# Expert down-projection re-tiled: each w2 unit holds two contraction tiles by the full model width, with a new semaphore for the finished output halves

A Trainium2 kernel in raw Bass, reviewed for correctness before it was run.

## The reference

~~~python
import jax, jax.numpy as jnp
from jax import lax
import numpy as np
D_MODEL = 1024
BATCH = 1
SEQ = 256
DEPTH = 2
MLA_HEADS = 8
MLA_NOPE = 64
MLA_ROPE = 32
MLA_V = 64
Q_LORA = 384
KV_LORA = 256
DSA_HEADS = 8
DSA_HEAD_DIM = 64
IDX_HEADS = 8
IDX_DIM = 32
TOPK_MAX = 256
D_FF = 2816
N_EXPERTS = 8
TOP_K = 2
D_FF_EXPERT = 3584
ROPE_THETA = 10000.0
Q_BLOCK = 128
NORM_EPS = 1e-5
MAX_POS_OFFSET = 1024
ALPHA = (2 * DEPTH) ** 0.25
BETA = (8 * DEPTH) ** -0.25
N_DENSE = (DEPTH + 1) // 2
N_MOE = DEPTH // 2
IN_SIZES = (
    Q_LORA,
    KV_LORA,
    MLA_ROPE,
    DSA_HEADS * DSA_HEAD_DIM,
    DSA_HEADS * DSA_HEAD_DIM,
    DSA_HEADS * DSA_HEAD_DIM,
    IDX_HEADS * IDX_DIM,
    IDX_DIM,
    IDX_HEADS,
    2 * D_MODEL,
)
D_IN = sum(IN_SIZES)
kernel_name = "hybrid_mla_dsa_deepnorm_moe"
def layer_norm(x, g, b):
    xf = x.astype(jnp.float32)
    mu = jnp.mean(xf, axis=-1, keepdims=True)
    var = jnp.mean(jnp.square(xf - mu), axis=-1, keepdims=True)
    return ((xf - mu) * lax.rsqrt(var + NORM_EPS) * g.astype(jnp.float32) + b.astype(jnp.float32)).astype(x.dtype)
def rms_norm(x, g):
    xf = x.astype(jnp.float32)
    ms = jnp.mean(jnp.square(xf), axis=-1, keepdims=True)
    return (xf * lax.rsqrt(ms + NORM_EPS) * g.astype(jnp.float32)).astype(x.dtype)
def rope(x, pos):
    d = x.shape[-1]
    inv = jnp.power(ROPE_THETA, -jnp.arange(0, d, 2, dtype=jnp.float32) / d)
    ang = pos.astype(jnp.float32)[:, :, None, None] * inv
    c, s = jnp.cos(ang), jnp.sin(ang)
    xf = x.astype(jnp.float32)
    x1, x2 = xf[..., : d // 2], xf[..., d // 2:]
    return jnp.concatenate([x1 * c - x2 * s, x1 * s + x2 * c], axis=-1).astype(x.dtype)
def to_blocks(a):
    B, S = a.shape[:2]
    return jnp.moveaxis(a.reshape((B, S // Q_BLOCK, Q_BLOCK) + a.shape[2:]), 1, 0)
def from_blocks(a):
    nb, B, Q = a.shape[:3]
    return jnp.moveaxis(a, 0, 1).reshape((B, nb * Q) + a.shape[3:])
def split_cols(a):
    idx = np.cumsum(IN_SIZES)[:-1].tolist()
    return jnp.split(a, idx, axis=-1)
def dense_causal_attention(q, k, v):
    S = q.shape[1]
    scale = q.shape[-1] ** -0.5
    key_pos = jnp.arange(S)
    def block(args):
        qb, start = args
        q_pos = start + jnp.arange(Q_BLOCK)
        logits = jnp.einsum('bqhd,bkhd->bhqk', qb, k).astype(jnp.float32) * scale
        logits = jnp.where(key_pos[None, :] <= q_pos[:, None], logits, -jnp.inf)
        p = jax.nn.softmax(logits, axis=-1).astype(v.dtype)
        return jnp.einsum('bhqk,bkhd->bqhd', p, v)
    starts = jnp.arange(0, S, Q_BLOCK)
    return from_blocks(lax.map(block, (to_blocks(q), starts)))
def mla_branch(c_q, c_kv, k_r, pos, g_q, w_uq, g_kv, w_ukv):
    B, S, _ = c_q.shape
    q = (rms_norm(c_q, g_q) @ w_uq).reshape(B, S, MLA_HEADS, MLA_NOPE + MLA_ROPE)
    q = jnp.concatenate([q[..., :MLA_NOPE], rope(q[..., MLA_NOPE:], pos)], axis=-1)
    kv = (rms_norm(c_kv, g_kv) @ w_ukv).reshape(B, S, MLA_HEADS, MLA_NOPE + MLA_V)
    k_nope, v = kv[..., :MLA_NOPE], kv[..., MLA_NOPE:]
    k_rope = rope(k_r[:, :, None, :], pos)
    k = jnp.concatenate([k_nope, jnp.broadcast_to(k_rope, (B, S, MLA_HEADS, MLA_ROPE))], axis=-1)
    o = dense_causal_attention(q, k, v)
    return o.reshape(B, S, MLA_HEADS * MLA_V)
def dsa_branch(q, k, v, q_i, k_i, w_i, pos):
    B, S, _ = q.shape
    n_sel = min(TOPK_MAX, S // 4)
    scale = DSA_HEAD_DIM ** -0.5
    q = rope(q.reshape(B, S, DSA_HEADS, DSA_HEAD_DIM), pos)
    k = rope(k.reshape(B, S, DSA_HEADS, DSA_HEAD_DIM), pos)
    v = v.reshape(B, S, DSA_HEADS, DSA_HEAD_DIM)
    q_i = rope(q_i.reshape(B, S, IDX_HEADS, IDX_DIM), pos)
    k_i = rope(k_i[:, :, None, :], pos)[:, :, 0, :]
    w_i = w_i * ((IDX_HEADS * IDX_DIM) ** -0.5)
    key_pos = jnp.arange(S)
    gather = jax.vmap(lambda a, ix: a[ix])
    def block(args):
        qb, qib, wib, start = args
        q_pos = start + jnp.arange(Q_BLOCK)
        dots = jnp.einsum('bqhd,bsd->bqhs', qib, k_i).astype(jnp.float32)
        score = jnp.einsum('bqh,bqhs->bqs', wib.astype(jnp.float32), jax.nn.relu(dots))
        score = jnp.where(key_pos[None, :] <= q_pos[:, None], score, -jnp.inf)
        _, idx = lax.top_k(score, n_sel)
        valid = idx <= q_pos[None, :, None]
        k_sel = gather(k, idx)
        v_sel = gather(v, idx)
        logits = jnp.einsum('bqhd,bqnhd->bqhn', qb, k_sel).astype(jnp.float32) * scale
        logits = jnp.where(valid[:, :, None, :], logits, -jnp.inf)
        p = jax.nn.softmax(logits, axis=-1).astype(v.dtype)
        return jnp.einsum('bqhn,bqnhd->bqhd', p, v_sel)
    starts = jnp.arange(0, S, Q_BLOCK)
    o = from_blocks(lax.map(block, (to_blocks(q), to_blocks(q_i), to_blocks(w_i), starts)))
    return o.reshape(B, S, DSA_HEADS * DSA_HEAD_DIM)
def mixer_sublayer(x, pos, w_in, g_q, w_uq, g_kv, w_ukv, w_o_mla, w_o_dsa, w_out):
    c_q, c_kv, k_r, dq, dk, dv, iq, ik, iw, gates = split_cols(x @ w_in)
    y_a = mla_branch(c_q, c_kv, k_r, pos, g_q, w_uq, g_kv, w_ukv) @ w_o_mla
    y_b = dsa_branch(dq, dk, dv, iq, ik, iw, pos) @ w_o_dsa
    g = jax.nn.sigmoid(gates.astype(jnp.float32)).astype(x.dtype)
    merged = g[..., :D_MODEL] * y_a + g[..., D_MODEL:] * y_b
    return merged @ w_out
def swiglu(x, w1, w3, w2):
    return (jax.nn.silu(x @ w1) * (x @ w3)) @ w2
def moe_ffn(x, w_router, w1, w3, w2):
    B, S, D = x.shape
    t = x.reshape(B * S, D)
    logits = (t @ w_router).astype(jnp.float32)
    top_val, top_idx = lax.top_k(logits, TOP_K)
    top_w = jax.nn.softmax(top_val, axis=-1)
    comb = jnp.sum(jax.nn.one_hot(top_idx, N_EXPERTS, dtype=jnp.float32) * top_w[..., None], axis=1)
    comb = comb.astype(t.dtype)
    y = jnp.zeros_like(t)
    for e in range(N_EXPERTS):
        y = y + comb[:, e:e + 1] * swiglu(t, w1[e], w3[e], w2[e])
    return y.reshape(B, S, D)
def setup_inputs(seed: int = 0) -> dict:
    key = jax.random.key(seed)
    ks = jax.random.split(key, 24)
    def nrm(k, shape, fan_in, s=1.0):
        return jax.random.normal(k, shape, jnp.float32) * (s * fan_in ** -0.5)
    def gain(k, shape):
        return 1.0 + 0.01 * jax.random.normal(k, shape, jnp.float32)
    x = jax.random.normal(ks[0], (BATCH, SEQ, D_MODEL), jnp.float32)
    offset = jax.random.randint(ks[1], (BATCH, 1), 0, MAX_POS_OFFSET, dtype=jnp.int32)
    positions = offset + jnp.arange(SEQ, dtype=jnp.int32)[None, :]
    return {
        "x": x,
        "positions": positions,
        "w_in": nrm(ks[2], (DEPTH, D_MODEL, D_IN), D_MODEL),
        "mla_q_norm": gain(ks[3], (DEPTH, Q_LORA)),
        "w_uq": nrm(ks[4], (DEPTH, Q_LORA, MLA_HEADS * (MLA_NOPE + MLA_ROPE)), Q_LORA),
        "mla_kv_norm": gain(ks[5], (DEPTH, KV_LORA)),
        "w_ukv": nrm(ks[6], (DEPTH, KV_LORA, MLA_HEADS * (MLA_NOPE + MLA_V)), KV_LORA),
        "w_o_mla": nrm(ks[7], (DEPTH, MLA_HEADS * MLA_V, D_MODEL), MLA_HEADS * MLA_V, BETA),
        "w_o_dsa": nrm(ks[8], (DEPTH, DSA_HEADS * DSA_HEAD_DIM, D_MODEL), DSA_HEADS * DSA_HEAD_DIM, BETA),
        "w_out": nrm(ks[9], (DEPTH, D_MODEL, D_MODEL), D_MODEL, BETA),
        "ln1_g": gain(ks[10], (DEPTH, D_MODEL)),
        "ln1_b": 0.01 * jax.random.normal(ks[11], (DEPTH, D_MODEL), jnp.float32),
        "ln2_g": gain(ks[12], (DEPTH, D_MODEL)),
        "ln2_b": 0.01 * jax.random.normal(ks[13], (DEPTH, D_MODEL), jnp.float32),
        "dense_w1": nrm(ks[14], (N_DENSE, D_MODEL, D_FF), D_MODEL),
        "dense_w3": nrm(ks[15], (N_DENSE, D_MODEL, D_FF), D_MODEL),
        "dense_w2": nrm(ks[16], (N_DENSE, D_FF, D_MODEL), D_FF, BETA),
        "moe_router": nrm(ks[17], (N_MOE, D_MODEL, N_EXPERTS), D_MODEL),
        "moe_w1": nrm(ks[18], (N_MOE, N_EXPERTS, D_MODEL, D_FF_EXPERT), D_MODEL),
        "moe_w3": nrm(ks[19], (N_MOE, N_EXPERTS, D_MODEL, D_FF_EXPERT), D_MODEL),
        "moe_w2": nrm(ks[20], (N_MOE, N_EXPERTS, D_FF_EXPERT, D_MODEL), D_FF_EXPERT, BETA),
    }
def reference(x, positions, w_in, mla_q_norm, w_uq, mla_kv_norm, w_ukv, w_o_mla, w_o_dsa, w_out,
              ln1_g, ln1_b, ln2_g, ln2_b, dense_w1, dense_w3, dense_w2,
              moe_router, moe_w1, moe_w3, moe_w2):
    for l in range(DEPTH):
        h = mixer_sublayer(x, positions, w_in[l], mla_q_norm[l], w_uq[l], mla_kv_norm[l], w_ukv[l],
                           w_o_mla[l], w_o_dsa[l], w_out[l])
        x = layer_norm(ALPHA * x + h, ln1_g[l], ln1_b[l])
        if l % 2 == 0:
            f = swiglu(x, dense_w1[l // 2], dense_w3[l // 2], dense_w2[l // 2])
        else:
            f = moe_ffn(x, moe_router[l // 2], moe_w1[l // 2], moe_w3[l // 2], moe_w2[l // 2])
        x = layer_norm(ALPHA * x + f, ln2_g[l], ln2_b[l])
    return x
_drawn_inputs = setup_inputs
def setup_inputs(seed=0):
    import zlib
    import numpy as np
    out = dict(_drawn_inputs(seed))
    spreads = {}
    factors = {'mla_q_norm': 8.0, 'mla_kv_norm': 8.0, 'ln1_g': 2.971, 'ln2_g': 2.952, 'ln2_b': 3.467}
    for name, (base, spread) in spreads.items():
        noise = np.random.default_rng([zlib.crc32(name.encode()), seed]).standard_normal(out[name].shape)
        drawn = base * np.exp(spread * noise) if base else spread * noise
        out[name] = __import__('jax').numpy.asarray(drawn.astype(out[name].dtype))
    for name, factor in factors.items():
        out[name] = (out[name] * factor).astype(out[name].dtype)
    return out
~~~

## The kernel before

This version passed the check below.

Parts that the change does not touch are left out, as marked.

~~~python
from contextlib import ExitStack
import concourse.bass as bass
from concourse import mybir
ALU = mybir.AluOpType
ACT = mybir.ActivationFunctionType
F32 = mybir.dt.float32
F32R = mybir.dt.float32r
I32 = mybir.dt.int32
AX_X = mybir.AxisListType.X
P = 128
D = 1024
SEQ = 256
T = SEQ // P
DEPTH = 2
KD = D // P
HEADS = 8
NOPE, ROPE, VDIM = 64, 32, 64
QK = NOPE + ROPE
Q_LORA, KV_LORA = 384, 256
DH = 64
IDX_HEADS, IDX_DIM = 8, 32
N_SEL = min(256, SEQ // 4)
D_FF = 2816
EXPERTS = 8
D_FFE = 3584
EPS = 1e-5
ALPHA = (2 * DEPTH) ** 0.25
THETA = 10000.0
C_Q = 0
C_KV = C_Q + Q_LORA
C_KR = C_KV + KV_LORA
C_DQ = C_KR + ROPE
C_DK = C_DQ + HEADS * DH
C_DV = C_DK + HEADS * DH
C_IQ = C_DV + HEADS * DH
C_IK = C_IQ + IDX_HEADS * IDX_DIM
C_IW = C_IK + IDX_DIM
C_GA = C_IW + IDX_HEADS
C_GB = C_GA + D
D_IN = C_GB + D
W = 512
STARTS = sorted(range(0, D_IN, W), key=lambda c: not c <= C_IQ < c + W)
CHUNKS = [(c, min(W, D_IN - c)) for c in STARTS]
NCH = len(CHUNKS)
assert STARTS[0] + W >= C_GA
ATT = 1 + sum(c < C_GA for c in STARTS[1:])
# ... lines 47 to 49 left out
DENSE = [(0, D_FF % W)] + [(c, W) for c in range(D_FF % W, D_FF, W)]
NG = D_FFE // W
CAP = P
MASKED = -1e30
TAKEN = -3e38
FLOOR = -3.2e38
SCATTER = ((2, 3), (4, 5))
FIRST_JOB = (0, 0)
PAIR_BANKS = (7, 2, 3, 7)
CREDIT = 1
UNUSED = 3e38
ROUND = 1.5 * 2 ** 23
TWO_PI = 6.283185307179586
HALF_PI = TWO_PI / 4
PI_F = 3.1415925
RQ = ROPE // 2
RD = DH // 2
NF = RQ + RD
UNIT = 4 * W
RAW = 7
SPLIT = 3
HEAD, REST = 0, 1
DG = len(DENSE)
PER_DENSE = 6 * DG
# ... lines 74 to 83 left out
MIXER = len(mixer_units(0))
LAYER = MIXER + PER_DENSE
STREAM = mixer_units(0) + ffn_units(DG) + mixer_units(1)
JOB = ffn_units(NG)
FIRST = len(STREAM)
PER_JOB = len(JOB)
HALVES = NCH + 2
EARLY = [FIRST + SPLIT - 1 + RAW + i for i in range(6)]
# ... lines 92 to 101 left out
def build(nc, a, out):
    ctx = ExitStack()
    with ctx:
        def sb(name, shape, dt=F32):
            return ctx.enter_context(nc.sbuf_tensor(name, shape, dt))
        def sem(name):
            return ctx.enter_context(nc.semaphore(name))
# ... lines 109 to 130 left out
        NSM, NPT = 4, 3
# ... lines 132 to 205 left out
        bank = [ctx.enter_context(nc.psum_tensor(f"bank{i}", [P, W], F32)) for i in range(8)]
        landed = [sem(f"landed{i}") for i in range(RAW)]
        landed_early = [sem(f"landed_early{i}") for i in range(len(EARLY))]
        heads_made, rests_made = sem("unit_heads_made"), sem("unit_rests_made")
        x_in, x_in2, first_in, first_head, first_rest = (sem(n) for n in ("x_first_half_in", "x_second_half_in", "first_unit_tail_in", "first_unit_front_head", "first_unit_front_rest"))
        small_in, router_in, lnp_in, out_done = (sem(n) for n in ("small_in", "router_in", "lnp_in", "out_done"))
        half_mm, w2_tile, ya_mm, w1_half, w3_half = (sem(n) for n in ("first_halves_mm", "w2_first_tile_mm", "mla_branch_mm", "w1_first_half_mm", "w3_first_half_mm"))
        c_rest, o_rest, m_rest, x_rest, h_rest, gat_rest, wr_ready = (
            sem(n) for n in ("latents_rest", "heads_rest", "merged_rest", "x_rest", "hidden_rest", "gathered_rest", "router_split"))
        consts = sem("consts_ready")
        sin_in, trig_done, tables = sem("sin_in_ready"), sem("trig_done"), sem("rope_tables_ready")
        proj_mm, proj_ev, gates, dq_roped = sem("proj_mm"), sem("proj_evacuated"), sem("gates_ready"), sem("dsa_q_roped")
        idx_roped, dsa_roped, qm_roped = (sem(n) for n in ("idx_roped", "dsa_roped", "qm_roped"))
        idx_tr, idx_ev, dots_mm, relu_ev, scored, selected = (
            sem(n) for n in ("idx_turned", "idx_evacuated", "dots_mm", "relu_ready", "head_scored", "keys_selected"))
        sq_done, ms_ready, rms_ready, lat_norm, c_tr, c_ev = (
            sem(n) for n in ("squares_summed", "mean_square_ready", "rms_ready", "latents_normed", "latents_turned", "latents_evacuated"))
        uq_mm, uq_ev, ukv_mm, ukv_ev, kr_put = (sem(n) for n in ("uq_mm", "uq_evacuated", "ukv_mm", "ukv_evacuated", "key_rope_placed"))
        dsa_tr, dsa_ev, mq_tr, mq_ev, mk_tr, mk_ev = (
            sem(n) for n in ("dsa_turned", "dsa_evacuated", "mla_q_turned", "mla_q_evacuated", "mla_k_turned", "mla_k_evacuated"))
        qk_mm, row_max, probs, p_tr, p_ev, pv_mm, o_ev = (
            sem(n) for n in ("qk_mm", "row_max_ready", "probs_ready", "probs_turned", "probs_evacuated", "pv_mm", "heads_normed"))
        o_tr, oT_ev, y_mm, merged, m_tr, m_ev, out_mm = (
            sem(n) for n in ("heads_turned", "heads_evacuated", "branches_mm", "merged", "merged_turned", "merged_evacuated", "out_mm"))
        ln_var, ln_rstd, ln_done, x_tr, x_ev = (sem(n) for n in ("ln_variance", "ln_rstd", "ln_done", "x_turned", "x_evacuated"))
        w1_mm, w3_mm, silu_ev, hid_ev, h_tr, h_ev, w2_mm = (
            sem(n) for n in ("w1_mm", "w3_mm", "silu_ready", "hidden_ready", "hidden_turned", "hidden_evacuated", "w2_mm"))
        route_mm, chosen, exp_in, exp_done, pos_mm, placed, routed = (
            sem(n) for n in ("router_mm", "experts_chosen", "router_exp_in", "router_exp_done", "positions_mm", "places_ready", "routed"))
        slot_ids, pos_put, comb_put, pick_put = (sem(n) for n in ("slot_ids_ready", "expert_places_ready", "expert_weights_ready", "pick_ready"))
        pair_put, x_head_made, x_rest_made = (sem(n) for n in ("pair_pick_ready", "x_parts_head", "x_parts_rest"))
        gat_mm, gat_ev, comb_tr, comb_ev, oe_ev, oe_rest, sc_mm, y_add = (
            sem(n) for n in ("gather_mm", "gather_evacuated", "pick_turned", "pick_turn_evacuated", "expert_out_ready", "expert_out_rest", "scatter_mm", "y_added"))
        pool_passed = sem("pool_passed_wait")
        y_stat, dve_passed = sem("expert_sum_statistics"), sem("dve_passed_wait")
        dve_step, act_step, pool_step = sem("dve_step"), sem("act_step"), sem("pool_step")
        def number(unit):
            return STREAM.index(unit)
        def used_up(unit):
            kind = unit[0]
            if kind in ("w1", "w3"):
                full, half = (w1_mm, w1_half) if kind == "w1" else (w3_mm, w3_half)
                return (full, T * (unit[1] + 1)) if unit[2] else (half, unit[1] + 1)
            if kind == "w2":
                return w2_mm, 2 * unit[1] + unit[2] + 1
            l = unit[1]
            if kind == "in":
                return (proj_mm, T * NCH * l + T * (unit[2] + 1)) if unit[3] else (half_mm, HALVES * l + unit[2] + 1)
            if kind == "out":
                return (out_mm, 4 * l + 2 * (T - 1) + unit[2] + 1) if unit[3] else (half_mm, HALVES * l + NCH + unit[2] + 1)
            if kind == "uq":
                return uq_mm, 4 * l + 2 * (unit[2] + 1)
            if kind == "ukv":
                return ukv_mm, 4 * (l + 1)
            return (ya_mm, 2 * l + unit[2] + 1) if kind == "oa" else (y_mm, 4 * l + 2 * (unit[2] + 1))
        def job_used_up(j, m):
            kind, g, half = JOB[m]
            past = 0 if m >= 0 else NG
            if kind == "w2":
                return w2_mm, nth(2 * NG, j, 2 * (DG - past) + 2 * g + half + 1)
            if half:
                return (w1_mm if kind == "w1" else w3_mm), nth(NG, j, T * DG - past + g + 1)
            return (w1_half if kind == "w1" else w3_half), nth(NG, j, DG - past + g + 1)
        def by_k(w, c, n, k0, k):
            return w[k0 * P:(k0 + k) * P, c:c + n].rearrange("(k p) n -> p k n", p=P)
        def source(unit):
            kind = unit[0]
            if kind == "in":
                c, n = CHUNKS[unit[2]]
                return by_k(a["w_in"][unit[1]], c, n, 4 * unit[3], 4), 4, n
            if kind == "out":
                return by_k(a["w_out"][unit[1]], unit[2] * W, W, 4 * unit[3], 4), 4, W
            if kind == "uq":
                return by_k(a["w_uq"][unit[1]], unit[2] * 384, 384, 0, 3), 3, 384
            if kind == "ukv":
                return by_k(a["w_ukv"][unit[1]], 0, 2 * W, 0, 2), 2, 2 * W
            if kind in ("oa", "ob"):
                return by_k(a[{"oa": "w_o_mla", "ob": "w_o_dsa"}[kind]][unit[1]], unit[2] * W, W, 0, 4), 4, W
            c, n = DENSE[unit[1]]
            if kind == "w2":
                return by_k(a["dense_w2"][0], unit[2] * W, W, c // P, n // P), n // P, W
            return by_k(a["dense_" + kind][0], c, n, 4 * unit[2], 4), 4, n
        def shape_of(n):
            return source(STREAM[n])[1:] if n < FIRST else (4, W)
        def as_weights(view, k, n):
            return view[:, 0:k * n].rearrange("p (k n) -> p k n", k=k)
        def is_early(n, j):
            return j is FIRST_JOB and n in EARLY
        def ring_turn(n, j):
            return n if j is FIRST_JOB and n < EARLY[0] else n - len(EARLY)
        def landing(n, j):
            return early[EARLY.index(n)] if is_early(n, j) else raw[:, ring_turn(n, j) % RAW, :]
        def slot_before(n, j):
# ... lines 299 to 304 left out
        def gate(l, h, t, b):
            return proj[:, t, (C_GB if b else C_GA) + h * W:(C_GB if b else C_GA) + (h + 1) * W], 8 * l + 4 * b + 2 * h + t + 1
        def halves(n, k, cols):
            return [as_weights(split[:, n % SPLIT, i, :], k, cols) for i in (HEAD, REST)]
        def x_no(k, t, h):
# ... lines 310 to 314 left out
        def make_head(act, n):
            k, cols = shape_of(n)
            act.wait_ge(landed[n % RAW], 16 * (n // RAW + 1))
            if n >= SPLIT:
                act.wait_ge(*used_up(STREAM[n - SPLIT]))
            act.copy(split[:, n % SPLIT, HEAD, 0:k * cols], raw[:, n % RAW, 0:k * cols]).then_inc(heads_made, 1)
        def make_rest(dve, n):
            k, cols = shape_of(n)
            dve.wait_ge(heads_made, n + 1)
            dve.tensor_tensor(split[:, n % SPLIT, REST, 0:k * cols], raw[:, n % RAW, 0:k * cols],
                              split[:, n % SPLIT, HEAD, 0:k * cols].bitcast(F32), ALU.subtract).then_inc(rests_made, 1)
        def job_head(act, j, m):
            n = FIRST + m
# ... lines 328 to 332 left out
            act.wait_ge(*job_used_up(j, m - SPLIT))
            act.copy(split[:, n % SPLIT, HEAD, :], landing(n, j)[:, :]).then_inc(heads_made, 1)
        def job_rest(dve, j, m):
            n = FIRST + m
            dve.wait_ge(heads_made, nth(PER_JOB, j, n + 1))
            dve.tensor_tensor(split[:, n % SPLIT, REST, :], landing(n, j)[:, :],
                              split[:, n % SPLIT, HEAD, :].bitcast(F32), ALU.subtract).then_inc(rests_made, 1)
        block = ctx.enter_context(nc.Block())
# ... lines 341 to 350 left out
        def all_jobs(eng, job):
            job(FIRST_JOB, "first")
            for j in range(1, EXPERTS - 1):
                job((j, 0), "odd" if j % 2 else "even")
            job((EXPERTS - 1, 0), "last")
            return crowded_experts(eng, lambda j, e: job(j, "extra"))
        OWN_GATHER, OWN_SCATTER, PAIR_GATHER = ("first", "extra"), ("last", "extra"), ("first", "even")
        def job_ahead(j):
# ... lines 359 to 365 left out
        def by_slot(b):
            return b[:, :].rearrange("p (k s) -> p k s", k=2)
        def small_loads(sp):
            sp.dma_start(posi[:, :], a["positions"].rearrange("o (t p) -> p (o t)", p=P), allow_slow_non_contiguous=True).then_inc(small_in, 16)
            sp.dma_start(invf[:, :], a["inv_freq"].partition_broadcast(P)).then_inc(small_in, 16)
            for l in range(DEPTH):
                sp.dma_start(gcol[:, l, 0:3], a["mla_q_norm"][l].rearrange("(k p) -> p k", p=P), allow_slow_non_contiguous=True).then_inc(small_in, 16)
                sp.dma_start(gcol[:, l, 3:5], a["mla_kv_norm"][l].rearrange("(k p) -> p k", p=P), allow_slow_non_contiguous=True).then_inc(small_in, 16)
        @block.sync
        def _(sp):
            x_src = a["x"][0].rearrange("(t p) d -> p t d", p=P)
            sp.dma_start(x[:, :, 0:W], x_src[:, :, 0:W]).then_inc(x_in, 16)
            src, k, cols = source(STREAM[0])
            for i, done in enumerate((landed[0], first_in)):
                sp.dma_start(as_weights(raw[:, 0, :], k, cols)[:, 2 * i:2 * i + 2, :], src[:, 2 * i:2 * i + 2, :]).then_inc(done, 16)
            sp.dma_start(x[:, :, W:D], x_src[:, :, W:D]).then_inc(x_in2, 16)
            for n, unit in enumerate(STREAM):
                if n == 0:
                    continue
                if n >= RAW:
                    sp.wait_ge(rests_made, n - RAW + 1)
                src, k, cols = source(unit)
                sp.dma_start(as_weights(raw[:, n % RAW, :], k, cols), src).then_inc(landed[n % RAW], 16)
                if n == SPLIT:
                    small_loads(sp)
            last_use = [(y_mm, 4 * DEPTH)] * 3 + [(m_tr, 4 * DEPTH)] + [(route_mm, 1)] * 2
            def expert_stream(j, e):
                for m, (kind, g, half) in enumerate(JOB):
                    n = FIRST + m
                    w = a["moe_" + kind][0][e]
                    src = by_k(w, half * W, W, 4 * g, 4) if kind == "w2" else by_k(w, g * W, W, 4 * half, 4)
                    if is_early(n, j):
                        sp.wait_ge(*last_use[EARLY.index(n)])
                        done = landed_early[EARLY.index(n)]
                    else:
                        sp.wait_ge(rests_made, nth(PER_JOB, j, slot_before(n, j) + 1))
                        done = landed[ring_turn(n, j) % RAW]
                    sp.dma_start(as_weights(landing(n, j), 4, W), src).then_inc(done, 16)
            expert_stream(FIRST_JOB, 0)
            for e in range(1, EXPERTS):
                expert_stream((e, 0), e)
            crowded_experts(sp, expert_stream)
            for t in range(T):
                for h in range(2):
                    at = slice(h * W, (h + 1) * W)
                    sp.wait_ge(ln_done, 2 * T * (2 * DEPTH - 1) + 2 * t + h + 1)
                    sp.dma_start(out[0, t * P:(t + 1) * P, at], x[:, t, at]).then_inc(out_done, 16)
            sp.wait_ge(out_done, 2 * T * 16)
        def slot_constants(pool):
            pool.wait_ge(merged, 4 * DEPTH)
            pool.memset(r_list[:, :, EXPERTS:16], UNUSED).then_inc(slot_ids, 1)
            pool.memset(ones[:, :], 1.0).then_inc(slot_ids, 1)
            pool.wait_ge(slot_ids, 2)
            pool.affine_select(out=before[:, :], in_=ones[:, :], compare_op=ALU.is_gt, fill=0.0,
                               base=0, pattern=[[1, P]], channel_multiplier=-1).then_inc(slot_ids, 1)
            pool.iota(slot_no[:, :], pattern=[[1, 2 * CAP]], base=1, channel_multiplier=0,
                      allow_small_or_imprecise_dtypes=True).then_inc(slot_ids, 1)
            pool.wait_ge(slot_ids, 4)
        def pool_experts(pool):
            pool.wait_ge(placed, 1)
            def weights_of(j, e):
                pool.wait_ge(y_add, nth(4, j, CREDIT))
                pool.tensor_copy(cur[:, 2:4], r_comb[:, :, bass.ds(e, 1)].rearrange("p t n -> p (t n)")).then_inc(comb_put, 1)
            def pair_picks(j, e):
                pool.tensor_copy(pair_pos.rearrange("p (t n) -> p t n", t=T), pos_of[:, :, bass.ds(e, 2)]).then_inc(pos_put, 2)
                pool.wait_ge(pos_put, nth(1, j, 2))
                pool.sem_inc(pool_passed, 1)
                for half in range(2):
                    for t in range(T):
# ... lines 435 to 437 left out
            def extra_pick(j, e):
                pool.wait_ge(comb_tr, nth(1, j, CREDIT))
                pool.tensor_copy(cur[:, 0:2], r_pos[:, :, bass.ds(e, 1)].rearrange("p t n -> p (t n)")).then_inc(pos_put, 1)
                pool.wait_ge(pos_put, nth(1, j, 1))
                pool.sem_inc(pool_passed, 1)
                for t in range(T):
                    ins = pool.tensor_scalar(pick[:, t, :], slot_no[:, CAP:2 * CAP], cur[:, t:t + 1], None, ALU.is_equal)
# ... lines 445 to 454 left out
        def _(pool):
# ... lines 456 to 461 left out
            step(pool.affine_select(out=ident[:, :], in_=ident[:, :], compare_op=ALU.not_equal, fill=1.0,
                                    base=0, pattern=[[-1, P]], channel_multiplier=1))
            pool.sem_inc(consts, 1)
            step(pool.memset(causal[:, :, :], 0.0))
            step(pool.memset(expo[:, :], -0.5))
            for t in range(T):
                step(pool.affine_select(out=causal[:, t, :], in_=causal[:, t, :], compare_op=ALU.is_ge, fill=MASKED,
                                        base=t * P, pattern=[[-1, SEQ]], channel_multiplier=1))
            pool.sem_inc(consts, 1)
            for l in range(DEPTH):
                for t in range(T):
# ... lines 473 to 494 left out
        def hT_of(g):
            return hT_odd if g % 2 else hT
        def dense_turn_bank(g, t):
            return bank[2 * t + (0 if g else 5)]
        def slots_of(g):
            return slice(g % 2 * CAP, (g % 2 + 1) * CAP)
        def act_dense(act):
# ... lines 502 to 508 left out
                    act.activation(silu[:, t, 0:n], bank[2 * t][:, 0:n], ACT.Silu).then_inc(silu_ev, 1)
            def turned(g):
                k = DENSE[g][1] // P
                for t in range(T):
                    act.wait_ge(h_tr, T * g + t + 1)
                    act.copy(hT_of(g)[:, HEAD, 0:k, t * P:(t + 1) * P], blocks(dense_turn_bank(g, t), k)).then_inc(h_ev, 1)
            for m, (kind, g, half) in enumerate(ffn_units(DG)):
                if (kind, half) == ("w1", 1):
                    silus(g)
                if (kind, half) == ("w2", 0) and g + 1 < DG:
                    turned(g + 1)
                if (kind, g, half) == ("w1", 1, 0):
                    turned(0)
                if m < PER_DENSE - 1:
                    make_head(act, MIXER + m + SPLIT)
        def router_weights(act):
            act.wait_ge(slot_ids, 4)
            act.dma_start(wr[:, :].rearrange("p (k e) -> p k e", k=KD), a["moe_router"][0].rearrange("(k p) e -> p k e", p=P)).then_inc(router_in, 16)
            act.wait_ge(router_in, 16)
            act.copy(wrs[:, HEAD, :], wr[:, :]).then_inc(wr_ready, 1)
        def act_experts(act):
            act.wait_ge(exp_in, 1)
            act.activation(r_exp, r_exp, ACT.Exp).then_inc(exp_done, 1)
            def expert_out(j, h):
                act.wait_ge(w2_mm, nth(2 * NG, j, 2 * (DG + NG) - 1 + h))
                act.wait_ge(sc_mm, nth(4, j, CREDIT))
                act.copy(oe[:, HEAD, h * W:(h + 1) * W], bank[4 + h][:, :]).then_inc(oe_ev, 1)
            def job(j, kind):
                def turned(g):
                    act.wait_ge(h_tr, nth(NG, j, T * DG + g + 1))
                    act.copy(hT[:, HEAD, :, slots_of(g)], blocks(bank[6], 4)).then_inc(h_ev, 1)
                def pair_head(r):
                    act.wait_ge(gat_mm, CREDIT + pair_gathered(j, r))
                    act.copy(xe_pair[:, HEAD, 2 * r:2 * r + 2, :], by_slot(bank[PAIR_BANKS[r]])).then_inc(gat_ev, 1)
                if kind != "first":
                    for h in range(2):
                        job_head(act, j, h)
                        if kind != "extra":
                            expert_out(job_ahead(j), h)
                if kind in OWN_GATHER:
                    for h in range(2):
                        act.wait_ge(gat_mm, CREDIT + own_gathered(j, kind, h))
                        act.copy(xeT[:, HEAD, 4 * h:4 * h + 4, :], blocks(bank[6 + h], 4)).then_inc(gat_ev, 1)
                if kind != "first":
                    job_head(act, j, 2)
                for m, (w, g, half) in enumerate(JOB):
                    up_end = (w, half) == ("w1", 1)
                    if up_end:
                        act.wait_ge(w1_mm, nth(NG, j, T * DG + g + 1))
                        act.wait_ge(hid_ev, nth(NG, j, T * DG + max(g - 1, 0)))
                        act.activation(silu[:, g % 2, :], bank[2 * (g % 2)][:, :], ACT.Silu).then_inc(silu_ev, 1)
                    if (w, g, half) == ("w2", NG - 2, 0):
                        turned(NG - 1)
                    if m + SPLIT < PER_JOB:
                        job_head(act, j, m + SPLIT)
                    if up_end and g:
                        turned(g - 1)
                    if (w, g, half) == ("w2", 1, 1):
                        act.wait_ge(comb_tr, nth(1, j, 1 + CREDIT))
                        act.wait_ge(sc_mm, nth(4, j, CREDIT))
                        act.copy(pickT[:, :], bank[7][:, 0:SEQ]).then_inc(comb_ev, 1)
                    if kind == "first" and (w, g, half) == ("w2", 2, 0):
                        act.wait_ge(rests_made, EARLY[0] + 1)
                        act.copy(x_parts[HEAD][:, :, :], x[:, :, :]).then_inc(x_head_made, 1)
                    if kind in PAIR_GATHER and (w, g, half) == ("w3", NG - 1, 1):
                        act.wait_ge(w3_mm, nth(NG, j, T * DG + NG))
                        pair_head(0)
                        pair_head(1)
                    if kind in PAIR_GATHER and (w, g, half) == ("w2", NG - 2, 0):
                        pair_head(2)
                        pair_head(3)
                if kind in OWN_SCATTER:
                    for h in range(2):
                        expert_out(j, h)
            act.sem_inc(comb_ev, CREDIT)
            act.sem_inc(oe_ev, CREDIT)
            all_jobs(act, job)
        @block.scalar
        def _(act):
# ... lines 588 to 607 left out
            for l in range(DEPTH):
# ... lines 609 to 759 left out
                else:
                    act_experts(act)
        def rest_of(dve, dst, src, done):
            return dve.tensor_tensor(dst[REST], src, dst[HEAD].bitcast(F32), ALU.subtract).then_inc(done, 1)
        def dve_dense(dve, step, layer_norm, add_residual):
            def hidden(g):
# ... lines 766 to 787 left out
            def w2_half(t, h):
                dve.wait_ge(w2_mm if t else w2_tile, 2 * DG - 1 + h)
                add_residual(t, h, 4 + 2 * t + h)
            layer_norm(1, x, w2_half, 2)
        def dve_experts(dve, step):
# ... lines 793 to 817 left out
            E = EXPERTS
# ... lines 819 to 853 left out
            def job(j, kind):
# ... lines 855 to 875 left out
                def turned(g):
                    dve.wait_ge(h_ev, nth(NG, j, T * DG + g + 1))
                    rest_of(dve, [hT[:, i, :, slots_of(g)] for i in (HEAD, REST)], blocks(bank[6], 4), h_rest)
                for m, (w, g, half) in enumerate(JOB):
# ... lines 880 to 910 left out
            extra = all_jobs(dve, job)
            dve.wait_ge(y_stat, 4 * extra + 4)
            dve.sem_inc(dve_passed, 1)
        @block.vector
        def _(dve):
# ... lines 916 to 946 left out
            def rope(v, t, heads, d, tab, done=None):
                h2 = d // 2
                c_ = tab[:, t, 0:1, :].to_broadcast([P, heads, d])
                A = ropeA[:, 0:heads * d].rearrange("p (h d) -> p h d", h=heads)
                B = ropeB[:, 0:heads * d].rearrange("p (h d) -> p h d", h=heads)
# ... lines 952 to 957 left out
                else:
                    ins.then_inc(done[0], 1)
                    dve.wait_ge(done[0], done[1])
            def rest_x(k, t, h):
                dve.wait_ge(x_ev, x_no(k, t, h))
# ... lines 963 to 966 left out
            def heads_of(v, heads):
                return v.rearrange("p (h d) -> p h d", h=heads)
            def half_stats(src, t, h):
                step(dve.bn_stats(stat[:, t, h, :], src[:, t, h * W:(h + 1) * W]))
            def layer_norm(k, src, add, turned=None, between=None):
                def variance(t):
                    step(dve.bn_aggr(mv[:, t, :], stat[:, t, :, :].rearrange("p a b -> p (a b)")))
# ... lines 974 to 1013 left out
                for h in range(2):
                    rest_x(turned, 1, h)
            def first_piece_rest(i, ready, done):
                dve.wait_ge(ready, 1)
                unit_raw, unit_head, unit_rest = (first_pieces(v)[i] for v in (raw[:, 0, :], split[:, 0, HEAD, :], split[:, 0, REST, :]))
                dve.tensor_tensor(unit_rest, unit_raw, unit_head.bitcast(F32), ALU.subtract).then_inc(done, 1)
            rest_x(0, 0, 0)
            first_piece_rest(0, first_head, first_rest)
# ... lines 1022 to 1029 left out
            for l in range(DEPTH):
# ... lines 1031 to 1092 left out
                R = N_SEL // 8
# ... lines 1094 to 1116 left out
                for t in range(T):
                    for h in range(2):
                        dve.wait_ge(ukv_mm, 4 * l + 2 * t + h + 1)
                        src = bank[2 * t + h][:, :].rearrange("p (h d) -> p h d", h=4)
                        dve.tensor_copy(heads_of(km[:, t, :], HEADS)[:, 4 * h:4 * h + 4, 0:NOPE], src[:, :, 0:NOPE])
                        dve.tensor_copy(heads_of(vm[:, t, :], HEADS)[:, 4 * h:4 * h + 4, :], src[:, :, NOPE:P]).then_inc(ukv_ev, 1)
                    dve.tensor_copy(heads_of(km[:, t, :], HEADS)[:, :, NOPE:QK],
                                    proj[:, t:t + 1, C_KR:C_DQ].to_broadcast([P, HEADS, ROPE])).then_inc(kr_put, 1)
# ... lines 1125 to 1223 left out
                else:
# ... lines 1225 to 1229 left out
                    layer_norm(3, y, None)
        def product(pe, out_, act_, w, first, last):
            pe.matmul(out_, act_[REST], w[HEAD], start=first, stop=False)
            pe.matmul(out_, act_[HEAD], w[HEAD], start=False, stop=False)
# ... lines 1234 to 1236 left out
        def x_at(k, t):
            return [xT[:, i, k, t * P:(t + 1) * P] for i in (HEAD, REST)]
        def cols(w, k, c0=0, n=None):
            return [v[:, k, c0:(c0 + n if n else None)] for v in w]
        def pe_mixer(pe, l, tp, turn_x, turn_half, x_split):
# ... lines 1242 to 1473 left out
        def pe_dense(pe, tp, turn_x, x_split):
# ... lines 1475 to 1482 left out
            for m, t in [(m, t) for m in range(last) for t in range(T)] + [(last + h, t) for t in range(T) for h in range(2)]:
# ... lines 1484 to 1494 left out
                if kind == "w2":
                    pe.wait_ge(h_rest, T * (g + 1))
                    for i in range(n_hid // P):
                        ins = product(pe, bank[4 + 2 * t + half][:, :], [hT_of(g)[:, s_, i, t * P:(t + 1) * P] for s_ in (HEAD, REST)],
                                      cols(w, i), g == 0 and i == 0, g == DG - 1 and i == n_hid // P - 1)
                    ins.then_inc(w2_mm if t else w2_tile, 1)
                    if t == T - 1 and half == 0 and g + 1 < DG:
                        turn(g + 1)
# ... lines 1503 to 1515 left out
        def pe_experts(pe, tp, turn_x, x_split):
# ... lines 1517 to 1536 left out
            E = EXPERTS
# ... lines 1538 to 1543 left out
            keep_warm(pe, 3, 2)
            def scatter(j, h):
                if h == 0:
                    pe.wait_ge(comb_ev, nth(1, j, 1 + CREDIT))
# ... lines 1548 to 1552 left out
            def own_gather(j, kind):
                pe.wait_ge(pick_put, 1 if kind == "first" else nth(1, j, 2 - EXPERTS))
                pe.wait_ge(h_rest, nth(NG, j, T * DG))
                pe.wait_ge(comb_ev, nth(1, j, CREDIT))
                for h in range(2):
# ... lines 1558 to 1578 left out
            def job(j, kind):
                g0 = T * DG
                slots = pair_half(kind)
                if kind in OWN_GATHER:
# ... lines 1583 to 1585 left out
                else:
                    x_of, picked = xe_pair[:, :, :, slots], pair_pick[:, :, slots].bitcast(F32)
                    pe.wait_ge(gat_rest, nth(2, j, 2 if kind == "even" else 4))
                def turn(g):
                    pe.wait_ge(hid_ev, nth(NG, j, g0 + g + 1))
                    pe.wait_ge(h_rest, nth(NG, j, g0 + g))
                    for i in range(4):
                        ins = tp(bank[6][:, i * P:(i + 1) * P], hid[:, g % 2, i * P:(i + 1) * P])
                    ins.then_inc(h_tr, 1)
                for m, (kind_w, g, half) in enumerate(JOB):
                    n = FIRST + m
                    w = halves(n, 4, W)
                    if kind_w == "w2":
                        if half == 0:
                            pe.wait_ge(h_rest, nth(NG, j, g0 + g + 1))
                        if (g, half) == (0, 0):
                            pe.wait_ge(y_add, nth(4, j, CREDIT))
                    elif half == 0:
                        if (kind_w, g) == ("w1", 1) and kind != "first":
                            pe.wait_ge(y_add, nth(4, j, CREDIT - 2))
                        elif g >= 2:
                            pe.wait_ge(hid_ev, nth(NG, j, g0 + g - 1))
                    pe.wait_ge(rests_made, nth(PER_JOB, j, n + 1))
                    if kind_w == "w2":
                        for i in range(4):
                            if kind == "last" and (g, half, i) == (NG - 1, 1, 3):
                                scatter(j, 0)
                            ins = product(pe, bank[4 + half][:, :], [hT[:, s_, i, slots_of(g)] for s_ in (HEAD, REST)], cols(w, i),
                                          g == 0 and i == 0, g == NG - 1 and i == 3)
                        ins.then_inc(w2_mm, 1)
                    else:
                        full, first_half, b1 = (w1_mm, w1_half, 0) if kind_w == "w1" else (w3_mm, w3_half, 1)
                        for i in range(4):
                            ins = product(pe, bank[2 * (g % 2) + b1][:, :], [x_of[:, s_, 4 * half + i, :] for s_ in (HEAD, REST)],
                                          cols(w, i), half == 0 and i == 0, half == 1 and i == 3)
                        ins.then_inc(full if half else first_half, 1)
                    if (kind_w, half) == ("w1", 1) and g:
                        turn(g - 1)
                    if kind in ("odd", "even", "last") and (kind_w, g) == ("w1", 0):
                        scatter(job_ahead(j), half)
                    if (kind_w, g, half) == ("w2", 1, 1):
                        for t in range(T):
                            ins = tp(bank[7][:, t * P:(t + 1) * P], picked[:, t, :])
                        ins.then_inc(comb_tr, 1)
                    if (kind_w, g, half) == ("w2", NG - 2, 0):
                        turn(NG - 1)
                    if kind in PAIR_GATHER:
                        if (kind_w, g, half) == ("w3", NG - 1, 0):
                            gather_pair(j, 0)
                        if (kind_w, g, half) == ("w3", NG - 1, 1):
                            gather_pair(j, 1)
                            gather_pair(j, 2)
                        if (kind_w, g, half) == ("w2", NG - 2, 0):
                            gather_pair(j, 3)
                if kind == "extra":
                    scatter(j, 0)
                if kind in OWN_SCATTER:
                    scatter(j, 1)
            for ready in (gat_mm, comb_tr, sc_mm):
                pe.sem_inc(ready, CREDIT)
            all_jobs(pe, job)
        def keep_warm(pe, b, n):
            for _ in range(n):
                pe.matmul(bank[b][:, 0:P], ident[:, :], ident[:, :], start=True, stop=True)
        @block.tensor
        def _(pe):
            def tp(dst, src):
                return pe.transpose(dst, src, ident[:, :])
            def turn_half(k, t, h):
                if k:
                    pe.wait_ge(ln_done, 2 * T * (k - 1) + 2 * t + h + 1)
                for i in range(4):
                    ins = tp(x_bank(k, t, h)[:, i * P:(i + 1) * P], x[:, t, (4 * h + i) * P:(4 * h + i + 1) * P])
                ins.then_inc(x_tr, 1)
            def turn_x(k, t):
                for h in range(2):
                    turn_half(k, t, h)
            def x_split(k, t, h):
                pe.wait_ge(x_rest, x_no(k, t, h))
            pe.wait_ge(consts, 1)
            for l in range(DEPTH):
                pe_mixer(pe, l, tp, turn_x, turn_half, x_split)
# ... lines 1668 to 1671 left out
_INS = ["x", "positions", "w_in", "mla_q_norm", "w_uq", "mla_kv_norm", "w_ukv", "w_o_mla", "w_o_dsa", "w_out",
        "ln1_g", "ln1_b", "ln2_g", "ln2_b", "dense_w1", "dense_w3", "dense_w2", "moe_router", "moe_w1", "moe_w3", "moe_w2"]
def kernel(**inputs):
# ... lines 1675 to 1682 left out
    for name, v in given.items():
        arrays[name + "_dram"] = v
        a[name] = nc.dram_tensor(name + "_dram", v.shape, mybir.dt.from_np(v.dtype), kind="ExternalInput").ap()
    out = nc.dram_tensor("out_dram", (1, SEQ, D), F32, kind="ExternalOutput").ap()
# ... lines 1687 to 1690 left out
~~~

## The change

Each expert `w2` unit used to be four contraction tiles by one 512-column half of the output. It now holds two contraction tiles by all 1024 columns, so weight rows are loaded as full contiguous rows and each unit feeds both accumulators, `bank[4]` and `bank[5]`. Both output halves now finish in the last unit, so a new semaphore `expert_mm` tells the Scalar engine when each half may be evacuated. `w2_mm` keeps one count per unit for recycling the split-weight slots, and the own-scatter jobs issue both scatters after the last unit.

~~~diff
--- before.py
+++ after.py
@@ -236,8 +236,9 @@
         pair_put, x_head_made, x_rest_made = (sem(n) for n in ("pair_pick_ready", "x_parts_head", "x_parts_rest"))
         gat_mm, gat_ev, comb_tr, comb_ev, oe_ev, oe_rest, sc_mm, y_add = (
             sem(n) for n in ("gather_mm", "gather_evacuated", "pick_turned", "pick_turn_evacuated", "expert_out_ready", "expert_out_rest", "scatter_mm", "y_added"))
         pool_passed = sem("pool_passed_wait")
+        expert_mm = sem("expert_out_half_mm")
         y_stat, dve_passed = sem("expert_sum_statistics"), sem("dve_passed_wait")
         dve_step, act_step, pool_step = sem("dve_step"), sem("act_step"), sem("pool_step")
         def number(unit):
             return STREAM.index(unit)
@@ -392,16 +393,16 @@
             def expert_stream(j, e):
                 for m, (kind, g, half) in enumerate(JOB):
                     n = FIRST + m
                     w = a["moe_" + kind][0][e]
-                    src = by_k(w, half * W, W, 4 * g, 4) if kind == "w2" else by_k(w, g * W, W, 4 * half, 4)
+                    src = by_k(w, 0, D, 4 * g + 2 * half, 2) if kind == "w2" else by_k(w, g * W, W, 4 * half, 4)
                     if is_early(n, j):
                         sp.wait_ge(*last_use[EARLY.index(n)])
                         done = landed_early[EARLY.index(n)]
                     else:
                         sp.wait_ge(rests_made, nth(PER_JOB, j, slot_before(n, j) + 1))
                         done = landed[ring_turn(n, j) % RAW]
-                    sp.dma_start(as_weights(landing(n, j), 4, W), src).then_inc(done, 16)
+                    sp.dma_start(as_weights(landing(n, j), 2, D) if kind == "w2" else as_weights(landing(n, j), 4, W), src).then_inc(done, 16)
             expert_stream(FIRST_JOB, 0)
             for e in range(1, EXPERTS):
                 expert_stream((e, 0), e)
             crowded_experts(sp, expert_stream)
@@ -529,9 +530,9 @@
         def act_experts(act):
             act.wait_ge(exp_in, 1)
             act.activation(r_exp, r_exp, ACT.Exp).then_inc(exp_done, 1)
             def expert_out(j, h):
-                act.wait_ge(w2_mm, nth(2 * NG, j, 2 * (DG + NG) - 1 + h))
+                act.wait_ge(expert_mm, nth(2, j, h + 1))
                 act.wait_ge(sc_mm, nth(4, j, CREDIT))
                 act.copy(oe[:, HEAD, h * W:(h + 1) * W], bank[4 + h][:, :]).then_inc(oe_ev, 1)
             def job(j, kind):
                 def turned(g):
@@ -1606,14 +1607,20 @@
                         elif g >= 2:
                             pe.wait_ge(hid_ev, nth(NG, j, g0 + g - 1))
                     pe.wait_ge(rests_made, nth(PER_JOB, j, n + 1))
                     if kind_w == "w2":
-                        for i in range(4):
-                            if kind == "last" and (g, half, i) == (NG - 1, 1, 3):
-                                scatter(j, 0)
-                            ins = product(pe, bank[4 + half][:, :], [hT[:, s_, i, slots_of(g)] for s_ in (HEAD, REST)], cols(w, i),
-                                          g == 0 and i == 0, g == NG - 1 and i == 3)
-                        ins.then_inc(w2_mm, 1)
+                        w = halves(n, 2, D)
+                        final = (g, half) == (NG - 1, 1)
+                        for h in range(2):
+                            for i in range(2):
+                                ins = product(pe, bank[4 + h][:, :], [hT[:, s_, 2 * half + i, slots_of(g)] for s_ in (HEAD, REST)],
+                                              cols(w, i, h * W, W), (g, half, i) == (0, 0, 0), final and i == 1)
+                            if final:
+                                ins.then_inc(expert_mm, 1)
+                        if final:
+                            pe.sem_inc(w2_mm, 1)
+                        else:
+                            ins.then_inc(w2_mm, 1)
                     else:
                         full, first_half, b1 = (w1_mm, w1_half, 0) if kind_w == "w1" else (w3_mm, w3_half, 1)
                         for i in range(4):
                             ins = product(pe, bank[2 * (g % 2) + b1][:, :], [x_of[:, s_, 4 * half + i, :] for s_ in (HEAD, REST)],
@@ -1636,12 +1643,11 @@
                             gather_pair(j, 1)
                             gather_pair(j, 2)
                         if (kind_w, g, half) == ("w2", NG - 2, 0):
                             gather_pair(j, 3)
-                if kind == "extra":
-                    scatter(j, 0)
                 if kind in OWN_SCATTER:
-                    scatter(j, 1)
+                    for h in range(2):
+                        scatter(j, h)
             for ready in (gat_mm, comb_tr, sc_mm):
                 pe.sem_inc(ready, CREDIT)
             all_jobs(pe, job)
         def keep_warm(pe, b, n):
~~~

## The check

The check is the build for the chip, then a run in the instruction-level simulator with its race detector on. The run must end, and the outputs must be finite and agree with the reference within bounds. The ways it can end:

A. it passes
B. a data race: two accesses to the same memory (SBUF, PSUM or DRAM) that nothing orders, a PSUM bank conflict among them
C. a semaphore race: a wait that different increments can meet, or an increment or clear that is not ordered with a wait and can change what the wait sees
D. deadlock or hang: instructions wait on each other for ever, whether the build finds the cycle, the simulator stops, or the run times out
E. NaN or inf turns up in an output or on the way
F. wrong values: finite, but they differ from the reference by more than the check allows
G. a read of memory that was never written or still holds another tile's data, or an access out of bounds
H. the build refuses the kernel: no space, an operand or instruction that the hardware rules do not allow, or a check of the builder such as low-precision accumulation
I. the chip stops the program with an error

## The review, before the run

**Layout and indices.** The source `by_k(w, 0, D, 4 * g + 2 * half, 2)` loads rows `(4g+2·half+i)·128`. The matmul pairs them with `hT[:, s_, 2 * half + i, slots_of(g)]`, which is the same hidden tile. `as_weights(..., 2, D)` covers 2·1024 = 2048 = `UNIT` elements, so the raw, early and split buffers still fit. `job_head` and `job_rest` copy whole units and ignore the layout. `cols(w, i, h * W, W)` selects the right half. Safe.

**Accumulation flags.** `(g, half, i) == (0, 0, 0)` is evaluated for each `h`, so banks 4 and 5 each get one start. Each gets one stop at `final and i == 1`. The groups are in different banks and output width is 512. Only the order in which the products of the two banks are interleaved changes. Safe.

**Banks 4 and 5 reused.** `pe.wait_ge(y_add, nth(4, j, CREDIT))` at `(0, 0)` covers all four additions of the job before. It precedes the now earlier first write to bank 5. Safe.

**hT reuse.** The transpose that lets Scalar overwrite a slot still follows the last `w2` reads of that slot in PE order. Safe.

**expert_mm.** It rises by two per job, each increment attached to the closing matmul of its half. `nth(2, j, h + 1)` matches. Scalar reads bank 4 while PE writes bank 5, so there is no bank conflict.

**Scatter and deadlock.** Both scatters of "last" and "extra" now follow the final unit, and Scalar's `expert_out` runs after its own unit loop. In other jobs, `job_head(act, j, 0)` needs only the old job's third-last unit. No cycle is visible, and the `sc_mm` counts are unchanged.

**w2_mm: the place that deserves the least trust.** The total is still 14 per job, but the increments no longer share one source. Units 1 to 13 use `ins.then_inc(w2_mm, 1)`, which fires when a matmul completes. Unit 14 uses a bare `pe.sem_inc(w2_mm, 1)`. The Trainium skill's PSUM page says a sequencer-only instruction waits for earlier engine instructions to be dispatched, not completed.

Elsewhere in the visible kernel, `sem_inc` either grants a credit before the engine's own increments or follows a wait, as in `pool.wait_ge(pos_put, ...)` then `pool.sem_inc(pool_passed, 1)`. Here it directly follows in-flight matmuls.

For unit 14's own slot this is harmless. Scalar reaches `job_head(act, j, 2)` only after `expert_out` has waited for both `expert_mm` counts. That holds on the "extra" path too, since the preceding own-scatter job ends with `expert_out`.

Units 12 and 13 are not covered. Taking the unit order implied by the turn points, the job ends (6-2,0)... as w2 of group 5, then w2 of group 6. Before unit 14's matmuls, PE waits on `rests_made` for that unit. That chain runs through `job_used_up(j, m - SPLIT)` and proves only that unit 11 completed.

So the completions of units 12 and 13 are both unordered with the bare increment. The next job's `job_head(..., 0)` waits for count 12 and `job_head(..., 1)` for count 13. Count 12 can be 11 completions plus the bare increment. Count 13 can be 12 completions plus it.

The `expert_out(..., 0)` between those heads does wait on a unit-14 matmul, and PE completes in order. That covers unit 13's slot, but only after `job_head(..., 0)` has gone. The count-12 wait has no such cover before Scalar overwrites unit 12's split slot.

A detector that treats sequencer and engine completion separately should report an ambiguous wait on `w2_mm`. If it sees only memory, it may report the split-slot overwrite. If the simulator retires `sem_inc` strictly after earlier matmuls, the version passes.

Chances: A 0.27, B 0.10, C 0.55, D 0.03, E 0.00, F 0.02, G 0.01, H 0.02, I 0.00.

Forecast: C.

## The result

The version failed with a semaphore race.

~~~text
SemaphoreRace: PE (I-10960) increments semaphore 195:w2_mm from 25 to 26 and is not ordered after Activation (I-2545)'s wait for it >= 24, which can be met by PE (I-10932) (incremented it to 24) and also by this update: on hardware the wait may pass after either.
~~~

## The repair

A later version passed the same check. Against the failing version:

~~~diff
--- before.py
+++ after.py
@@ -525,19 +525,22 @@
         def router_weights(act):
             act.wait_ge(slot_ids, 4)
             act.dma_start(wr[:, :].rearrange("p (k e) -> p k e", k=KD), a["moe_router"][0].rearrange("(k p) e -> p k e", p=P)).then_inc(router_in, 16)
             act.wait_ge(router_in, 16)
             act.copy(wrs[:, HEAD, :], wr[:, :]).then_inc(wr_ready, 1)
         def act_experts(act):
             act.wait_ge(exp_in, 1)
             act.activation(r_exp, r_exp, ACT.Exp).then_inc(exp_done, 1)
             def expert_out(j, h):
-                act.wait_ge(expert_mm, nth(2, j, h + 1))
+                if h == 0:
+                    act.wait_ge(expert_mm, nth(1, j, 1))
+                else:
+                    act.wait_ge(w2_mm, nth(2 * NG, j, 2 * (DG + NG)))
                 act.wait_ge(sc_mm, nth(4, j, CREDIT))
                 act.copy(oe[:, HEAD, h * W:(h + 1) * W], bank[4 + h][:, :]).then_inc(oe_ev, 1)
             def job(j, kind):
                 def turned(g):
                     act.wait_ge(h_tr, nth(NG, j, T * DG + g + 1))
                     act.copy(hT[:, HEAD, :, slots_of(g)], blocks(bank[6], 4)).then_inc(h_ev, 1)
                 def pair_head(r):
                     act.wait_ge(gat_mm, CREDIT + pair_gathered(j, r))
                     act.copy(xe_pair[:, HEAD, 2 * r:2 * r + 2, :], by_slot(bank[PAIR_BANKS[r]])).then_inc(gat_ev, 1)
@@ -1608,24 +1611,21 @@
                             pe.wait_ge(hid_ev, nth(NG, j, g0 + g - 1))
                     pe.wait_ge(rests_made, nth(PER_JOB, j, n + 1))
                     if kind_w == "w2":
                         w = halves(n, 2, D)
                         final = (g, half) == (NG - 1, 1)
                         for h in range(2):
                             for i in range(2):
                                 ins = product(pe, bank[4 + h][:, :], [hT[:, s_, 2 * half + i, slots_of(g)] for s_ in (HEAD, REST)],
                                               cols(w, i, h * W, W), (g, half, i) == (0, 0, 0), final and i == 1)
-                            if final:
+                            if final and h == 0:
                                 ins.then_inc(expert_mm, 1)
-                        if final:
-                            pe.sem_inc(w2_mm, 1)
-                        else:
-                            ins.then_inc(w2_mm, 1)
+                        ins.then_inc(w2_mm, 1)
                     else:
                         full, first_half, b1 = (w1_mm, w1_half, 0) if kind_w == "w1" else (w3_mm, w3_half, 1)
                         for i in range(4):
                             ins = product(pe, bank[2 * (g % 2) + b1][:, :], [x_of[:, s_, 4 * half + i, :] for s_ in (HEAD, REST)],
                                           cols(w, i), half == 0 and i == 0, half == 1 and i == 3)
                         ins.then_inc(full if half else first_half, 1)
                     if (kind_w, half) == ("w1", 1) and g:
                         turn(g - 1)
                     if kind in ("odd", "even", "last") and (kind_w, g) == ("w1", 0):
~~~

## Which parts matter

Each of these was run through the same check:

- only the part of the repair at lines 534 to 534 (from `act.wait_ge(expert_mm, nth(2, j, h + 1))`) of the failing version: failed with a semaphore race, as before
- only the part of the repair at lines 1617 to 1622 (from `if final:`) of the failing version: deadlocked ("DeadlockException: Deadlock detected! / simulate(): machine quiescent with 45 timeline(s) still parked — deadlock: /   core 0 I-10994: parked on DeviceAcquire { device: Engine { engine: PE, component: WAIT_STAGE }, role: OTHER, parts: DeviceParts { mask: 65535, mode: 0 } }")

## Why

**The fault.** The failing version ends each expert job with two kinds of `w2_mm` update. Thirteen units use `ins.then_inc(w2_mm, 1)`, attached to a matmul. The last unit's final matmul carries `expert_mm`, so its `w2_mm` count is a separate `pe.sem_inc(w2_mm, 1)`.

The Trainium skill's PSUM page says that a sequencer-only instruction waits only until earlier engine instructions have been dispatched. An increment attached to the producing instruction fires on completion. The bare increment therefore does not by itself wait for the matmuls before it to complete.

**The numbers.** `D_FF % W` is 256, so `DENSE` has one narrow and five full groups and `DG` is 6. `NG` is 7. The dense layer counts `w2_mm` twice per group (only for the second tile), which makes 12. The first expert job raises it from 12 to 26. The update "from 25 to 26" is then that job's fourteenth `w2` unit, the bare increment.

The value 24 is the twelfth unit, `(g, half) == (5, 1)`. The wait is `job_used_up(j, m - SPLIT)` with `j` at the second job and `m = 0`, so the unit is `JOB[-3]`. With `past = NG` the base is 2·(6−7)+2·5+1+1 = 10. If `nth` adds 14 per job (its definition is left out), this gives 24. Inside the first job the loop stops short of this unit, because of `if m + SPLIT < PER_JOB`.

The instruction numbers agree if `product` emits three matmuls and each wait is one instruction. From I-10932 there are two waits and 12 matmuls, one wait and 12 matmuls, then the bare increment. That is 28 steps, to I-10960.

**The order of events.** Of the `w2` counts, the head copy for the last unit waits only for unit 11. Units 12 and 13 may still be running when the bare increment is issued. Eleven completions take the count to 23, and the bare increment may then make it 24. The Activation wait can then pass before unit 12 has completed, and `act.copy` may overwrite the split slot that unit 12 reads.

**What the repair does.** The cure is in the PE part: every unit, the last included, now uses `ins.then_inc(w2_mm, 1)`. A count of 24 then follows from matmul completions alone. This removes the race and does not merely hide it.

The change in `expert_out` fits its waits to the new counts. With `expert_mm` raised only for `h == 0`, the first half waits for `nth(1, j, 1)`. The second half waits for `w2_mm`, for the first job at 2·(DG+NG) = 26, now a true completion.

**What the part runs decide.** The Activation part alone left the bare increment and failed with the race as before. The PE part alone deadlocked. There `expert_mm` rises once per job, while Activation still waits for `nth(2, j, h + 1)`.

In code order, the second job on Activation runs `expert_out(job_ahead(j), 1)` before `job_head(act, j, 2)`. If `job_ahead(j)` is the first job (its body is left out), that call waits for 2, which needs the last `w2` unit of the second job on PE. Before that, PE must pass the unit at `m = 2`, whose `rests_made` wait needs that head. Each waits for the other. The printed line names a parked PE instruction; which wait held it is not settled, since the body of `scatter` is partly left out.

**Not involved.** The new weight layout, the hidden-tile index, the accumulation flags and the moved scatters are untouched by the repair. Whether two increments could be attached to one matmul is not shown.

## On a chip

Yes, it could do harm: nothing shown holds the bare increment back until unit 12's matmuls have finished, so Activation may overwrite split weights they are reading and the expert output could be wrong. This rests on the Trainium skill's PSUM page (increments on sequencer-only instructions are not completion signals) and on the slot reuse in `job_head`. How often the window opens on hardware is not shown.

## The review in hindsight

The forecast was right. The deciding step was to ask what kind of instruction carried each `w2_mm` count, and then which later wait could be met by the wrong one: "Count 12 can be 11 completions plus the bare increment." It also checked slot by slot what else ordered the reuse. It found the first `job_head` of the next job to be the one without cover. The tool named exactly that pair, a wait for 24 = 12 + 12 and the bare update to 26.

Three small points remain. The line that `sem_inc` elsewhere grants a credit or follows a wait is not borne out for `pool.sem_inc(consts, 1)`, which follows `step(...)`, whose body is left out. The sentence "the job ends (6-2,0)..." is garbled, though the unit order it goes on to state is right. The counts were also kept relative to the job and never turned into the real values 24, 25 and 26, which `DG = 6` and `NG = 7` give directly.

## What to carry to other kernels

When a change moves a completion count from an engine instruction to a bare `sem_inc`, treat that increment as unordered with the matmuls before it, unless the engine first passes a wait that covers them or an explicit drain. Look for every wait on the same semaphore that it could satisfy early, at its own count or a lower one, above all in the next trip, where a slot is reused. Keep the increment on the producing instruction. If that instruction must signal two waiters, see whether both can read one semaphore, and change the increments and the wait thresholds together: here the PE side alone deadlocked and the Activation side alone still raced.
